# A change to a kernel

A Trainium2 kernel in Tile for eight cores. Each change is traced through the code before it is run; then its result is given, and at the end why.

## The inputs

From the reference program:

~~~python
D_MODEL = 1024
BATCH = 1
SEQ = 512
DEPTH = 1
HEAD_DIM = 64
RMS_EPS = 1e-6
DSWA_PATTERNS = ((128, 1), (512, 4), (2048, 16))
DSWA_HEADS_PER_GROUP = 4
DSWA_HEADS = len(DSWA_PATTERNS) * DSWA_HEADS_PER_GROUP
DSWA_BLOCK = 128
A_WIDTH = DSWA_HEADS * HEAD_DIM
GLA_HEADS = 4
GLA_DK = D_MODEL // 2 // GLA_HEADS
GLA_DV = D_MODEL // GLA_HEADS
GLA_GATE_RANK = 16
GLA_TAU = 16.0
GLA_CHUNK = 64
DSA_HEADS = 12
IDX_HEADS = 8
IDX_DIM = 64
IDX_TOPK = 256
DSA_QBLOCK = 128
REL_BUCKETS = 32
REL_MAX_DIST = 2048
N_BIAS_HEADS = DSWA_HEADS + DSA_HEADS
D_FF = -(-8 * D_MODEL // (3 * 256)) * 256
PLE_DIM = 256
_IN_WIDTHS = (
    A_WIDTH, A_WIDTH, A_WIDTH,
    GLA_HEADS * GLA_DK, GLA_HEADS * GLA_DK,
    GLA_HEADS * GLA_DV, GLA_HEADS * GLA_DV, GLA_GATE_RANK,
    DSA_HEADS * HEAD_DIM, HEAD_DIM, HEAD_DIM,
    IDX_HEADS * IDX_DIM, IDX_DIM, IDX_HEADS,
)
N_IN = sum(_IN_WIDTHS)
kernel_name = "hybrid_dswa_gla_dsa_gated_block"
_drawn_inputs = setup_float32
def setup_float32(seed: int = 0) -> dict:
    key = jax.random.key(0)
    ks = iter(jax.random.split(key, 32))
    def nrm(shape, scale):
        return jax.random.normal(next(ks), shape, jnp.float32) * scale
    def gain(shape):
        return 1.0 + nrm(shape, 0.05)
    D = D_MODEL
    return {
        "x": nrm((BATCH, SEQ, D), 1.0),
        "p": nrm((DEPTH, BATCH, SEQ, PLE_DIM), 1.0),
        "rel_bias": nrm((REL_BUCKETS, N_BIAS_HEADS), 0.2),
        "norm_mix": gain((DEPTH, D)),
        "w_in": nrm((DEPTH, D, N_IN), D ** -0.5),
        "qn_a": gain((DEPTH, HEAD_DIM)),
        "kn_a": gain((DEPTH, HEAD_DIM)),
        "qn_c": gain((DEPTH, HEAD_DIM)),
        "kn_c": gain((DEPTH, HEAD_DIM)),
        "w_alpha2": nrm((DEPTH, GLA_GATE_RANK, GLA_HEADS * GLA_DK), GLA_GATE_RANK ** -0.5),
        "b_alpha": nrm((DEPTH, GLA_HEADS * GLA_DK), 0.1),
        "gla_norm": gain((DEPTH, GLA_DV)),
        "w_out_a": nrm((DEPTH, DSWA_HEADS_PER_GROUP * HEAD_DIM, D), (DSWA_HEADS_PER_GROUP * HEAD_DIM) ** -0.5),
        "w_out_b": nrm((DEPTH, GLA_HEADS * GLA_DV, D), (GLA_HEADS * GLA_DV) ** -0.5),
        "w_out_c": nrm((DEPTH, DSA_HEADS * HEAD_DIM, D), (DSA_HEADS * HEAD_DIM) ** -0.5),
        "w_gate": nrm((DEPTH, D, 3 * D), D ** -0.5),
        "b_gate": nrm((DEPTH, 3 * D), 0.1),
        "w_o": nrm((DEPTH, D, D), D ** -0.5),
        "norm_ffn": gain((DEPTH, D)),
        "w_ffn_gate": nrm((DEPTH, D, D_FF), D ** -0.5),
        "w_ffn_up": nrm((DEPTH, D, D_FF), D ** -0.5),
        "w_ffn_down": nrm((DEPTH, D_FF, D), D_FF ** -0.5),
        "norm_ple": gain((DEPTH, D)),
        "w_ple_gate": nrm((DEPTH, D, D), D ** -0.5),
        "w_ple_proj": nrm((DEPTH, PLE_DIM, D), PLE_DIM ** -0.5),
    }
def setup_float32(seed=0):
    import zlib
    import numpy as np
    out = dict(_drawn_inputs(seed))
    spreads = {}
    factors = {'qn_a': 8.0,
     'kn_a': 8.0,
     'qn_c': 8.0,
     'kn_c': 8.0,
     'b_alpha': 3.862,
     'gla_norm': 3.583,
     'b_gate': 4.271,
     'norm_ple': 22.812,
     'rel_bias': 4.822}
    for name, (base, spread) in spreads.items():
        noise = np.random.default_rng([zlib.crc32(name.encode()), seed]).standard_normal(out[name].shape)
        drawn = base * np.exp(spread * noise) if base else spread * noise
        out[name] = __import__('jax').numpy.asarray(drawn.astype(out[name].dtype))
    for name, factor in factors.items():
        out[name] = (out[name] * factor).astype(out[name].dtype)
    return out
def setup_inputs():
    return {k: jnp.asarray(v).astype(jnp.bfloat16) for k, v in setup_float32(0).items()}
~~~

## The kernel

This version passes the check below. Parts that the changes do not touch are left out, as marked.

~~~python
import math
import ml_dtypes
import numpy as np
import concourse.bass as bass
from concourse import mybir
BF = mybir.dt.bfloat16
F32 = mybir.dt.float32
AF = mybir.ActivationFunctionType
ALU = mybir.AluOpType
AX = mybir.AxisListType
NEG = -1e30
GROUPS = [list(range(8))]
# ... lines 13 to 20 left out
TC0 = 0
TC1 = 1022
TC2 = 1278
TCC = 1534
TW = 2112
# ... lines 26 to 34 left out
def _onehot_tables():
# ... lines 36 to 39 left out
    cc = _onehot(d, d >= 0)
    return g0, g12, cc
def kernel(tc, ins, outs):
    nc = tc.nc
    out = outs[0]
    V, S, P, T, Y = nc.vector, nc.scalar, nc.gpsimd, nc.tensor, nc.sync
# ... lines 46 to 54 left out
    pid = Y.partition_id()
    hh = (pid >> 1).with_bounds(min_val=0, max_val=3)
    pp = (pid & 1).with_bounds(min_val=0, max_val=1)
    gpid = P.partition_id()
    gpp = (gpid & 1).with_bounds(min_val=0, max_val=1)
    x_d = ins["x"][0]
    w_in = ins["w_in"][0]
    import contextlib
    with contextlib.ExitStack() as es:
        W = es.enter_context(tc.tile_pool(name="w", bufs=1))
        R8 = es.enter_context(tc.tile_pool(name="r8", bufs=8))
        R = es.enter_context(tc.tile_pool(name="r", bufs=2))
        PS = es.enter_context(tc.tile_pool(name="ps", bufs=6, space=bass.MemoryType.PSUM))
        PT = es.enter_context(tc.tile_pool(name="pt", bufs=2, space=bass.MemoryType.PSUM))
        DR = es.enter_context(tc.tile_pool(name="dr", bufs=1, space=bass.MemoryType.DRAM))
        groups = [("wc", "wple"), ("wob", "mrD"), ("uG", "fT"), ("acc", "LC"), ("wab", "wo", "oAll"), ("wg", "wfd"),
                  ("oh", "rG"), ("tabs", "nA"), ("uTR", "wf"), ("biasC", "mF"), ("xgf", "work", "zf0"), ("bpack", "rsbA"), ("junk", "hT"),
                  ("uo", "zf2", "prs"), ("ika", "zf1", "h2"), ("xo", "qkA"), ("biasA", "mG"), ("kva", "oR"), ("iqn", "oB"), ("iqs", "vA")]
        TAGS = {n: "s%d" % i for i, g in enumerate(groups) for n in g}
        B1 = {"qin", "kin", "kend", "vB", "kendT", "attT", "sqo", "yg0", "yg1", "yg2", "GT", "sqf", "fo", "sqe", "eo", "oT"}
        B2 = set()
        def wt(shape, name, dt=BF):
            return W.tile(shape, dt, name=name, tag=TAGS.get(name, name))
        def at(shape, name, dt=BF):
            if name in B1:
                return R8.tile(shape, dt, name=name, tag="b1")
            if name in B2:
                return R.tile(shape, dt, name=name, tag="rst")
            return W.tile(shape, dt, name=name, tag=TAGS.get(name, name))
        def ps(name="ps"):
            return PS.tile([128, 512], F32, name=name, tag="ps")
        def pst(name="pst"):
            return PT.tile([128, 1024], BF, name=name, tag="pt")
        dma_log = []
        def wdma(out, in_):
            d = Y.dma_start(out=out, in_=in_)
            size = 1
            for n in out.shape:
                size *= n
            dma_log.append((d, size))
            ahead = 0
            for e, sz in reversed(dma_log[:-1]):
                ahead += sz
                if ahead >= 4 * 65536 * 2:
                    tc.add_manual_dep(d.ins, e.ins.name, mybir.DependencyInfo(mybir.DependencyClass.Sync, mybir.DependencyReason.DATA), reason="bounded queue")
                    break
        xo = wt([64, 1024], "xo")
        Y.dma_start(out=xo[:], in_=x_d[bass.ds(pid * 64, 64), :])
        cst = wt([128, 384], "cst")
        S.dma_start(out=cst[:], in_=c_cst[:, :])
        idb, jb, gm = cst[:, 0:128], cst[:, 128:256], cst[:, 256:384]
        gcol = wt([128, 3, 8], "gcol")
# ... lines 107 to 114 stand in the diff
        for hf in range(2):
            Y.dma_start(out=cm[64 * hf:64 * hf + 64, :], in_=bass.AP(c_cm, 448 - 64 * pid + 256 * hf, [[1, 64], [1, 256]]))
        oh = wt([33, TW], "oh")
        Y.dma_start(out=oh[:, TC0:TC1], in_=c_g0[:, bass.ds(2 - 2 * pp, 1022)])
        Y.dma_start(out=oh[:, TC1:TCC], in_=c_g12[:, :])
        Y.dma_start(out=oh[:, TCC:TW], in_=c_cc[:, bass.ds(448 - 64 * pid, 578)])
        rb = wt([33, 16], "rb")
        V.memset(rb[:], 0.0)
        V.memset(rb[32:33, :], 1.0)
        Y.dma_start(out=rb[0:32, 0:3], in_=ins["rel_bias"][:, 0:12].rearrange("b (g h) -> b g h", h=4)[:, :, bass.ds(hh, 1)].rearrange("b g o -> b (g o)"))
        Y.dma_start(out=rb[0:32, 3:15], in_=ins["rel_bias"][:, 12:24])
        colb = wt([128, 16], "colb")
        V.memset(colb[:], 0.0)
        def col(src, off, dst_p, c, dims, n):
# ... lines 129 to 140 stand in the diff
        wb = wab[:, 0:4096].rearrange("p (j k n) -> p j k n", j=4, k=8)
        wa = wab[:, 4096:8704].rearrange("p (k t s) -> p k t s", k=8, t=9)
        for j, off in enumerate([hh * 128 + 2304, hh * 128 + 2816, hh * 256 + pp * 128 + 3328, hh * 256 + pp * 128 + 4352]):
# ... lines 144 to 170 stand in the diff
        P.memset(onesf[:], 1.0)
        mhalf = wt([128, 1], "mhalf", F32)
        P.memset(mhalf[:], -0.5)
        scm = wt([128, 512], "scm")
        P.memset(scm[:], 1.0)
        P.memset(scm[:, 0::64], 0.0)
        iif = wt([128, 64], "iif", F32)
        P.tensor_copy(iif[0:64, :], idb[0:64, 0:64])
        P.tensor_copy(iif[64:128, :], idb[64:128, 64:128])
        iib = wt([128, 2, 128], "iib")
        P.memset(iib[:], 0.0)
        jj = wt([64, 128], "jj", F32)
# ... lines 183 to 186 left out
        colf = wt([128, 16], "colf", F32)
        V.tensor_copy(colf[:], colb[:])
        V.tensor_scalar(out=colf[:, 0:1], in0=colb[:, 0:1], scalar1=0.125, scalar2=None, op0=ALU.mult)
        V.tensor_scalar(out=colf[:, 2:3], in0=colb[:, 2:3], scalar1=0.125, scalar2=None, op0=ALU.mult)
        V.tensor_scalar(out=colf[:, 5:6], in0=colb[:, 5:6], scalar1=0.5, scalar2=None, op0=ALU.mult)
        V.tensor_scalar(out=colf[:, 7:10], in0=colb[:, 7:10], scalar1=0.5, scalar2=None, op0=ALU.mult)
        def rsqrt(out_ap, in_ap, n, scale, parts):
            tmp = R.tile([128, 16], F32, name="rsm", tag="rsm")
            V.tensor_scalar(out=tmp[0:parts, 0:n], in0=in_ap, scalar1=scale, scalar2=EPS, op0=ALU.mult, op1=ALU.add)
            P.tensor_tensor(out=out_ap, in0=tmp[0:parts, 0:n], in1=mhalf[0:parts, :].to_broadcast([parts, n]), op=ALU.pow)
        def row_bcast(rs, n, name):
            dg = R.tile([64, 4, 64], F32, name="dg_" + name, tag="dg")
            V.tensor_tensor(out=dg[:, 0:n, :], in0=iif[0:64, :].unsqueeze(1).to_broadcast([64, n, 64]), in1=rs.unsqueeze(2).to_broadcast([64, n, 64]), op=ALU.mult)
            pb = ps("pbc_" + name)
            T.matmul(pb[:, 0:64 * n], onesf[:], dg[:, 0:n, :], start=True, stop=True)
            return pb
# ... lines 203 to 205 left out
        xgf = at([128, 8, 64], "xgf", F32)
        uo = at([128, 8, 2, 64], "uo")
# ... lines 208 to 213 left out
        junk = at([64, 1024], "junk")
# ... lines 215 to 231 left out
        V.tensor_tensor(out=ikf[:], in0=pki[:, 0:64], in1=rsbI[:], op=ALU.mult)
        mI = at([128, 2, 64], "mI")
        V.tensor_copy(mI[:, 0, :], ikf[:])
        V.tensor_tensor(out=mI[:, 1, :], in0=ikf[:], in1=mI[:, 0, :], op=ALU.subtract)
        xgn = xgf[:, :, ::-1]
        uo1 = at([128, 8, 64], "uo1")
        V.tensor_tensor(out=uo1[:], in0=xgn, in1=rsbI[:].unsqueeze(1).to_broadcast([128, 8, 64]), op=ALU.mult)
# ... lines 239 to 243 left out
        ika = at([128, 8, 2, 64], "ika")
        uG = at([128, 8, 8, 64], "uG")
        alT = at([16, 8, 64], "alT")
        with tc.collective(replica_groups=GROUPS, shared_outs=[ika[:], uG[:], alT[:]], sems=3) as cc:
            sems = cc.sems
            incs = [cc.remote_dma_broadcast_einops(ika[:].rearrange("p r s c -> p r (s c)"), mI[:].rearrange("p s c -> p (s c)"), remote_sem=sems[0], repeat="R p f -> S p R f"),
                    cc.remote_dma_broadcast_einops(uG[:].rearrange("p r k c -> p r (k c)"), uo1[:].rearrange("p k c -> p (k c)"), remote_sem=sems[1], repeat="R p f -> S p R f"),
                    cc.remote_dma_broadcast_einops(alT[:], alo[:], remote_sem=sems[2], repeat="R p f -> S p R f")]
            for i, t_ in enumerate([ika, uG, alT]):
                cc.wait_inc(sems[i], incs[i], acquire=[t_[:]])
# ... lines 254 to 256 left out
        iqn = at([128, 2, 256], "iqn")
        S.copy(iqn[:, 0, :], pq[:, 0:256])
        V.tensor_tensor(out=iqn[:, 1, :], in0=pq[:, 0:256], in1=iqn[:, 0, :], op=ALU.subtract)
        iqs = at([128, 4, 2, 64], "iqs")
# ... lines 261 to 264 left out
        for k in range(8):
            for s in range(2):
                for e in range(2):
                    T.matmul(pw[64 * e:64 * e + 64, 0:8], uo[:, k, s, :], wc[:, k, 1472:1480], start=(k == 0 and s == 0), stop=(k == 7 and s == 1))
        iws = at([128, 4], "iws", F32)
        for e in range(2):
            V.tensor_copy(iws[64 * e:64 * e + 64, :], pw[64 * e:64 * e + 64, 0:8].rearrange("p (t e) -> p t e", e=2)[:, :, e])
        prr = ps("prr")
        T.matmul(prr[:, 0:1], jj[:], rso[:], start=True, stop=True)
        rsr = at([128, 2], "rsr", F32)
        V.tensor_copy(rsr[:, 0:1], prr[:, 0:1])
        V.scalar_tensor_tensor(out=rsr[:, 1:2], in0=rsr[:, 0:1], scalar=1.0 / 64, in1=rsr[:, 0:1], op0=ALU.mult, op1=ALU.mult)
        pk = ps("pk")
# ... lines 278 to 283 stand in the diff
        T.matmul(pss[0:64, 0:1], sqk[:], ones[0:64, 0:1], start=True, stop=True)
        rs2 = at([64, 1], "rs2", F32)
        V.scalar_tensor_tensor(out=rs2[:], in0=rso[:], scalar=1.0 / 64, in1=rso[:], op0=ALU.mult, op1=ALU.mult)
        rsk = at([64, 1], "rsk", F32)
        rsqrt(rsk[:], pss[0:64, 0:1], 1, rs2[:, 0:1], 64)
        V.tensor_tensor(out=rsk[:], in0=rsk[:], in1=rso[:], op=ALU.mult)
        kg = at([64, 64], "kg", F32)
        S.activation(kg[:], pk[0:64, 0:64], AF.Copy, scale=colf[0:64, 1:2])
        V.tensor_tensor(out=mk[:, 64:128], in0=pk[0:64, 64:128], in1=rsbI[0:64, :], op=ALU.mult)
        pb = row_bcast(rsk[:], 1, "k")
        V.tensor_tensor(out=mk[:, 0:64], in0=pb[0:64, 0:64], in1=kg[:], op=ALU.mult)
        kva = at([64, 8, 128], "kva")
        with tc.collective(replica_groups=GROUPS, shared_outs=[kva[:]], sems=1) as cc:
# ... lines 297 to 318 stand in the diff
        with tc.high_priority():
            cur = score[:]
            for r in range(16):
                V.max(vals[:, 8 * r + 1:8 * r + 9], cur)
                if r < 15:
                    nxt = work[:, r % 2, :]
                    V.match_replace(out=nxt, in_to_replace=vals[:, 8 * r + 1:8 * r + 9], in_values=cur, imm_value=-3e38)
# ... lines 326 to 328 left out
            S.copy(oth[64:128, :], vals[0:64, :])
# ... lines 330 to 334 left out
            V.tensor_scalar(out=selm[:], in0=score[:], scalar1=thr[:, 0:1], scalar2=NEG, op0=ALU.is_lt, op1=ALU.mult)
        tabs = at([16, TW], "tabs")
        for j in range(5):
            pb = ps("pb")
            n = min(512, TW - 512 * j)
            T.matmul(pb[0:16, 0:n], rb[:], oh[:, 512 * j:512 * j + n], start=True, stop=True)
            S.copy(tabs[:, 512 * j:512 * j + n], pb[0:16, 0:n])
        tabd = DR.tile([16, TW], BF, name="tabd")
        Y.dma_start(out=tabd[:], in_=tabs[:])
        td = tabd[:]
        def tab_ap(off, dims):
            return bass.AP(td.tensor, off + td.offset, dims)
# ... lines 347 to 357 stand in the diff
            V.tensor_copy(uT[:, k:k + 2, :].rearrange("p k (r c) -> p k r c", r=8), uG[:, :, k:k + 2, :].rearrange("p r k c -> p k r c"))
        uR = uTR[:, :, 512:768].rearrange("p k (f t) -> p k f t", f=2)
        P.tensor_copy(uR, uT.rearrange("p k (t f) -> p k f t", f=4)[:, :, bass.ds(gpp * 2, 2), :])
        def proj_all(dst, lhs):
            for k in range(8):
                T.matmul(dst, lhs(k), uG[:, :, k, :], start=(k == 0), stop=(k == 7))
        bpack = at([128, 5, 512], "bpack", F32)
        pz = ps("pz")
        T.matmul(pz[:], wa2[:], alT[:].rearrange("p r c -> p (r c)"), start=True, stop=True)
        zab = bpack[:, 0, :]
        S.activation(zab, pz[:], AF.Abs, bias=colf[:, 6:7])
        zmn = bpack[:, 1, :]
# ... lines 370 to 376 stand in the diff
        S.activation(ep, bcum, AF.Exp, scale=1.0 / 16)
        en = bpack[:, 4, :]
        S.activation(en, bcum, AF.Exp, scale=-1.0 / 16)
        pbq = ps("pbq")
        proj_all(pbq[:], lambda k: wb[:, 0, k, :])
        qin = at([128, 512], "qin")
        V.scalar_tensor_tensor(out=qin[:], in0=pbq[:], scalar=128 ** -0.5, in1=ep, op0=ALU.mult, op1=ALU.mult)
        pbk = ps("pbk")
        proj_all(pbk[:], lambda k: wb[:, 1, k, :])
# ... lines 386 to 392 stand in the diff
            for k in range(8):
                T.matmul(pv[:, a * 128:(a + 1) * 128], uT[:, k, a * 128:(a + 1) * 128], wb[:, 2, k, :], start=(k == 0), stop=(k == 7))
        S.copy(vB[:], pv[:].rearrange("p (a d) -> p a d", a=4))
        pr = ps("pbr")
        proj_all(pr[:], lambda k: wb[:, 3, k, :])
        th = bpack[:, 2, :]
# ... lines 399 to 404 stand in the diff
        sqq = at([128, 384], "sqq")
        S.activation(sqq[:], pcq[:, 0:384], AF.Square)
        pss = ps("pssq")
        for t in range(6):
            for e in range(2):
                sl = slice(64 * e, 64 * e + 64)
                T.matmul(pss[sl, t:t + 1], sqq[sl, t * 64:(t + 1) * 64], ones[sl, 0:1], start=True, stop=True)
        rsq = at([128, 6], "rsq", F32)
        rsqrt(rsq[:], pss[:, 0:6], 6, rsr[:, 1:2], 128)
        V.tensor_scalar(out=rsq[:], in0=rsq[:], scalar1=rsr[:, 0:1], scalar2=None, op0=ALU.mult)
        qT2 = at([64, 6, 2, 64], "qT2")
        for e in range(2):
            sl = slice(64 * e, 64 * e + 64)
            S.activation(qT2[:, :, e, :], pcq[sl, 0:384].rearrange("p (t q) -> p t q", t=6), AF.Copy, scale=colf[sl, 0:1])
        vC = at([128, 4, 64], "vC")
        pt = pst("pt_v")
        for a in range(8):
            pb_ = 64 * (a % 2)
            T.transpose(pt[pb_:pb_ + 64, (a // 2) * 64:(a // 2) * 64 + 64], kva[:, a, 64:128], idb[0:64, 0:64])
        S.copy(vC[:], pt[:, 0:256].rearrange("p (a d) -> p a d", a=4))
        kT = kva[:, :, 0:64]
        LC = at([128, 6, 512], "LC", F32)
        for t in range(6):
            pl = ps("plC")
# ... lines 429 to 461 stand in the diff
        wpp, wpg = wple[:, 0:2, :], wple[:, 2:10, :]
        kendT = at([128, 4, 128], "kendT")
        pt = pst("pt_ke")
        for a in range(4):
            T.transpose(pt[:, a * 128:(a + 1) * 128], kend[:, 2 * a:2 * a + 2, :], idb[:])
        S.copy(kendT[:], pt[:, 0:512].rearrange("p (a d) -> p a d", a=4))
        patt = ps("patt")
        for a in range(4):
            T.matmul(patt[:, a * 128:(a + 1) * 128], kin[:, a * 128:(a + 1) * 128], qin[:, a * 128:(a + 1) * 128], start=True, stop=True)
        attT = at([128, 4, 128], "attT")
        V.tensor_tensor(out=attT[:], in0=patt[:].rearrange("p (a d) -> p a d", a=4), in1=gm[:].unsqueeze(1).to_broadcast([128, 4, 128]), op=ALU.mult)
# ... lines 473 to 479 left out
        for n in range(1, 7):
            a, b = n // 2, n % 2
            V.scalar_tensor_tensor(out=stf[:, n, :], in0=stf[:, n - 1, :], scalar=ep[:, 64 * n + 63:64 * n + 64], in1=pkv[b][:, a * 128:(a + 1) * 128], op0=ALU.mult, op1=ALU.add)
        S.copy(stb[:], stf)
        ptq, ptk = pst("pt_aq"), pst("pt_ak")
        for r in range(2):
            T.transpose(ptq[:, r * 128:(r + 1) * 128], nA[:, 5 * r:5 * r + 2, :], jb[:])
            for i, n, m_ in ((1, 2, jb), (2, 3, idb), (3, 4, idb)):
                T.transpose(ptq[64:128, 256 * i + r * 128:256 * i + 128 + r * 128], nA[:, 5 * r + n, :], m_[:])
        for a in range(4):
            T.transpose(ptk[0:64, a * 128:(a + 1) * 128], nA[:, 10 + a, :], idb[:])
        qkA = at([128, 1024], "qkA")
        qkB = at([64, 512], "qkB")
        S.activation(qkA[:, 0:256], ptq[:, 0:256], AF.Copy, scale=colf[:, 2:3])
# ... lines 494 to 506 stand in the diff
            for b in range(2):
                n = 2 * a + b
                if n >= 1:
                    T.matmul(poT[:, n * 64:(n + 1) * 64], stb[:, n - 1, :], qin[:, n * 64:(n + 1) * 64], start=False, stop=(b == 1))
        mB = at([128, 8, 66], "mB")
        P.memset(mB[:, :, 64:66], 0.0)
        V.scalar_tensor_tensor(out=mB[:, :, 0:64], in0=poT[:].rearrange("p (s c) -> p s c", s=8), scalar=colf[:, 5:6], in1=sr.rearrange("p (s c) -> p s c", s=8), op0=ALU.mult, op1=ALU.mult)
        sqo = at([128, 512], "sqo")
        S.activation(sqo[:], poT[:], AF.Square)
# ... lines 516 to 519 left out
        V.tensor_tensor(out=mB[0:64, :, 65], in0=pss[0:64, 0:8], in1=mB[0:64, :, 64], op=ALU.subtract)
        rB = at([128, 8, 66], "rB")
        with tc.collective(replica_groups=GROUPS, shared_outs=[rB[:]], sems=1) as cc:
# ... lines 523 to 607 stand in the diff
        oC = at([128, 6, 64], "oC")
        nmC = at([128, 6], "nmC", F32)
        lC = at([128, 6], "lC", F32)
        for g in range(2):
            poC = ps("poC")
            for t in range(3 * g, 3 * g + 3):
                V.tensor_tensor_reduce(out=LC[:, t, :], in0=LC[:, t, :], in1=pm[:], scale=-1.0, scalar=3e38, op0=ALU.add, op1=ALU.min, accum_out=nmC[:, t:t + 1])
                pC = R.tile([128, 512], BF, name="pCe", tag="pAe")
                S.activation(pC[:], LC[:, t, :], AF.Exp, bias=nmC[:, t:t + 1], scale=-1.0, accum_out=lC[:, t:t + 1])
                pt = pst("pt_pC")
                for j in range(4):
                    T.transpose(pt[:, j * 128:(j + 1) * 128], pC[:, j * 128:(j + 1) * 128], idb[:])
                pTC = R.tile([128, 512], BF, name="pTC", tag="pTA")
                V.tensor_copy(pTC[:], pt[:, 0:512])
                for j in range(4):
                    T.matmul(poC[:, (t % 3) * 64:(t % 3) * 64 + 64], pTC[:, j * 128:(j + 1) * 128], vC[:, j, :], start=(j == 0), stop=(j == 3))
            gs = slice(3 * g, 3 * g + 3)
            lr = at([128, 3], "lr%d" % g, F32)
            V.reciprocal(lr[:], lC[:, gs])
            oCr = at([128, 3, 64], "oCr%d" % g)
            V.tensor_tensor(out=oCr[:], in0=poC[:, 0:192].rearrange("p (t d) -> p t d", t=3), in1=lr[:].unsqueeze(2).to_broadcast([128, 3, 64]), op=ALU.mult)
            pt = pst("pt_oC")
            for t in range(3):
                T.transpose(pt[0:64, t * 128:(t + 1) * 128], oCr[:, t, :], idb[:])
# ... lines 632 to 637 stand in the diff
            V.tensor_tensor(out=GT[:, 4 * h:4 * h + 4], in0=GAB[:, 4 * h:4 * h + 4], in1=ygc[:, 4 * h:4 * h + 4], op=ALU.add)
        ph = ps("ph")
        for f in range(8):
            for k in range(8):
                T.matmul(ph[:, f * 64:(f + 1) * 64], wo[:, k, f * 128:(f + 1) * 128], GT[:, k, :], start=(k == 0), stop=(k == 7))
        hT = at([128, 8, 64], "hT", F32)
        for h in range(2):
            sl = slice(4 * h, 4 * h + 4)
            V.tensor_tensor(out=hT[:, sl], in0=ph[:, 256 * h:256 * h + 256].rearrange("p (k c) -> p k c", k=4), in1=xoT[:, sl, ::-1], op=ALU.add)
        def row_stats(h_tile, nm_):
            sq = at([128, 8, 64], "sq" + nm_)
# ... lines 649 to 658 left out
        rsbA = at([128, 8, 64], "rsbA", F32)
        with tc.collective(replica_groups=GROUPS, shared_outs=[fT[0], fT[1], rsbA[:]], sems=3) as cc:
            sems = cc.sems
            incs = []
            for h in range(2):
                sl = slice(4 * h, 4 * h + 4)
                V.tensor_tensor(out=fo[:, sl], in0=hT[:, sl], in1=gcol[:, 1, sl].unsqueeze(2).to_broadcast([128, 4, 64]), op=ALU.mult)
                incs.append(cc.remote_dma_broadcast_einops(fT[h].rearrange("p s k c -> p s (k c)"), fo[:, sl].rearrange("p k c -> p (k c)"), remote_sem=sems[h], repeat="R p f -> S p R f"))
            pb = row_stats(hT, "f")
            rsm = at([128, 64], "rsmf", F32)
            V.tensor_scalar(out=rsm[:], in0=pb[:, 0:64], scalar1=0.5, scalar2=None, op0=ALU.mult)
            incs.append(cc.remote_dma_broadcast_einops(rsbA[:], rsm[:], remote_sem=sems[2], repeat="R p f -> S p R f"))
            cc.wait_inc(sems[0], incs[0], acquire=[fT[0]])
            cc.wait_inc(sems[1], incs[1], acquire=[fT[1]])
            cc.wait_inc(sems[2], incs[2], acquire=[rsbA[:]])
        rsv = rsbA[:].rearrange("p s c -> p (s c)")
        mF = at([128, 3, 512], "mF")
# ... lines 676 to 697 left out
        h2 = at([128, 8, 64], "h2", F32)
        with tc.collective(replica_groups=GROUPS, shared_outs=[rD[:, 0], rD[:, 1]], sems=2) as cc:
            sems = cc.sems
            incs = []
            for h in range(2):
# ... lines 703 to 711 left out
                incs.append(cc.remote_dma_broadcast_einops(rD[:, h], mD[:, h].rearrange("p s k c -> p s (k c)"), remote_sem=sems[h], rearrange="R p S f -> S p R f"))
            for h in range(2):
                cc.wait_inc(sems[h], incs[h], acquire=[rD[:, h]])
# ... lines 715 to 723 left out
        pt = pst("pt_p")
# ... lines 725 to 731 left out
        prs = at([128, 8, 64], "prs", F32)
# ... lines 733 to 735 left out
        V.tensor_scalar(out=rse[:], in0=pbe[:, 0:64], scalar1=0.5, scalar2=None, op0=ALU.mult)
        oR = at([64, 2, 512], "oR")
        oAll = at([64, 2, 8, 512], "oAll")
        with tc.collective(replica_groups=GROUPS, shared_outs=[oAll[:, 0], oAll[:, 1]], sems=2) as cc:
            sems = cc.sems
            incs = []
            for h in range(2):
# ... lines 743 to 753 left out
                pt = pst("pt_o")
# ... lines 755 to 757 left out
                incs.append(cc.remote_dma_broadcast_einops(oAll[:, h], oR[:, h, :], remote_sem=sems[h], repeat="R p f -> S p R f"))
            for h in range(2):
                cc.wait_inc(sems[h], incs[h], acquire=[oAll[:, h]])
        for h in range(2):
            Y.dma_start(out=out[0][:, 512 * h:512 * h + 512].rearrange("(s p) d -> p s d", p=64), in_=oAll[:, h])
~~~

## The check

Each version is built for the chip and then run in the instruction-level simulator with its race detector on. The run must end, and the outputs must be finite and agree with the reference within bounds. A version can fail by a data race, a semaphore race, a deadlock, NaN or inf, wrong values, a read of memory that it has not written, or a refusal by the build. The simulator fills memory that was never written with NaN and refuses most reads of bytes that still belong to an earlier tile. Tile gives a tile its slot at its first write; tiles of one tag take their slots in the order in which the code first writes them, while other ready work may be reordered; a deadlock over slots is found when the kernel is built. The race detector takes semaphore waits and drains, with what follows from them, as order. Queue order serves between TensorE's matmuls and transposes, except in the row-tile case below; on another engine it does not order a compute instruction's write after an earlier compute instruction's read, whatever the distance. It also counts as data races, when nothing orders them, two engines on one PSUM bank and 32-partition quadrant, reads included; two matmuls from different row tiles of one tiling mode into one bank and quadrant; and two Pool instructions in which different Q7 cores both read or both write the same 16 partitions, the cores being counted from each operand's start partition. A wait on an engine's compute instruction covers its earlier compute instructions. Most reads of SBUF or PSUM bytes last written under another tensor's name are refused, padding included.

## Change 1, to the kernel above

~~~diff
--- before.py
+++ after.py
@@ -107,8 +107,8 @@
         S.dma_start(out=gcol[:, 0, :], in_=bass.AP(ins["norm_mix"], 0, [[1, 128], [128, 8]]))
         wc = wt([128, 8, 1480], "wc")
         wc_src = w_in[:, 5392:6872].rearrange("(k p) n -> p k n", p=128)
-        for j in range(2):
-            Y.dma_start(out=wc[:, 4 * j:4 * j + 4, 768:1480], in_=wc_src[:, 4 * j:4 * j + 4, 768:1480])
+        for c0, c1 in ((1408, 1480), (896, 1408), (768, 896)):
+            Y.dma_start(out=wc[:, :, c0:c1], in_=wc_src[:, :, c0:c1])
         wal = wt([128, 8, 16], "wal")
         Y.dma_start(out=wal[:], in_=w_in[:, 5376:5392].rearrange("(k p) n -> p k n", p=128))
         cm = wt([128, 256], "cm")
@@ -129,12 +129,6 @@
             Y.dma_start(out=colb[dst_p:dst_p + n, c:c + 1], in_=bass.AP(src, off, dims + [[1, 1]]))
         two = [[0, 2], [1, 64]]
         col(ins["b_alpha"], hh * 128, 0, 6, [[1, 128]], 128)
-        col(ins["qn_c"], 0, 0, 0, two, 128)
-        col(ins["kn_c"], 0, 0, 1, [[1, 64]], 64)
-        col(ins["qn_a"], 0, 0, 2, two, 128)
-        col(ins["kn_a"], 0, 0, 3, two, 128)
-        col(ins["gla_norm"], pp * 128, 0, 5, [[1, 128]], 128)
-        Y.dma_start(out=colb[:, 7:10], in_=bass.AP(ins["b_gate"], pid * 384, [[1, 128], [128, 3]]))
         wa2 = wt([16, 128], "wa2")
         Y.dma_start(out=wa2[:], in_=ins["w_alpha2"][0][:, bass.ds(hh * 128, 128)])
         wab = wt([128, 8704], "wab")
@@ -144,27 +138,19 @@
             wdma(wb[:, j], w_in[:, bass.ds(off, 128)].rearrange("(k p) n -> p k n", p=128))
         for k in range(0, 8, 4):
             wdma(wc[:, k:k + 4, 0:768], wc_src[:, k:k + 4, 0:768])
+        col(ins["qn_c"], 0, 0, 0, two, 128)
+        col(ins["kn_c"], 0, 0, 1, [[1, 64]], 64)
+        col(ins["qn_a"], 0, 0, 2, two, 128)
+        col(ins["kn_a"], 0, 0, 3, two, 128)
+        col(ins["gla_norm"], pp * 128, 0, 5, [[1, 128]], 128)
+        Y.dma_start(out=colb[:, 7:10], in_=bass.AP(ins["b_gate"], pid * 384, [[1, 128], [128, 3]]))
         wa_src = w_in[:, 0:2304].rearrange("(k p) (t s) -> p k t s", p=128, s=256)
         for d, t in enumerate([0, 1, 2, 5, 4, 7, 8, 3, 6]):
             wdma(wa[:, :, d, :], wa_src[:, :, t, bass.ds(hh * 64, 64)])
-        wg = wt([128, 8, 384], "wg")
-        wg_src = ins["w_gate"][0][:, bass.ds(pid * 384, 384)].rearrange("(k p) n -> p k n", p=128)
-        for k in range(0, 8, 4):
-            wdma(wg[:, k:k + 4], wg_src[:, k:k + 4])
-        Y.dma_start(out=gcol[:, 1, :], in_=bass.AP(ins["norm_ffn"], 0, [[1, 128], [128, 8]]))
-        Y.dma_start(out=gcol[:, 2, :], in_=bass.AP(ins["norm_ple"], 0, [[1, 128], [128, 8]]))
         def wload(tile_, src, kk_, step):
             v = src.rearrange("(k p) n -> p k n", p=128)
             for k in range(0, kk_, step):
                 wdma(tile_[:, k:k + step], v[:, k:k + step])
-        wob = wt([128, 8, 1024], "wob")
-        wload(wob, ins["w_out_b"][0], 8, 2)
-        woa = wt([128, 2, 1024], "woa")
-        wload(woa, ins["w_out_a"][0], 2, 2)
-        woc = wt([128, 6, 1024], "woc")
-        wload(woc, ins["w_out_c"][0], 6, 2)
-        po = wt([64, 256], "po")
-        Y.dma_start(out=po[:], in_=ins["p"][0][0][bass.ds(pid * 64, 64), :])
         ones = wt([128, 128], "ones")
         P.memset(ones[:], 1.0)
         onesf = wt([64, 128], "onesf", F32)
@@ -278,6 +264,22 @@
         proj_own(pk[0:64, 0:64], 768, 64, rev=False)
         proj_own(pk[0:64, 64:128], 832, 64, rev=False)
         mk = at([64, 128], "mk")
+        pss_ = ps("pscore")
+        acc = at([128, 2, 512], "acc", F32)
+        for t in range(4):
+            pi = ps("pidx")
+            for s in range(2):
+                T.matmul(pi[:], iqs[:, t, :, :], ika[:, :, s, :], start=(s == 0), stop=(s == 1))
+            rl = R.tile([128, 512], F32, name="rl", tag="LA")
+            S.activation(rl[:], pi[:], AF.Relu)
+            if t == 0:
+                V.tensor_scalar(out=acc[:, 0, :], in0=rl[:], scalar1=iws[:, 0:1], scalar2=None, op0=ALU.mult)
+            else:
+                V.scalar_tensor_tensor(out=acc[:, t % 2, :], in0=rl[:], scalar=iws[:, t:t + 1], in1=acc[:, (t + 1) % 2, :], op0=ALU.mult, op1=ALU.add)
+        for hf in range(2):
+            T.matmul(pss_[64 * hf:64 * hf + 64, 0:256], iif[:], acc[:, 1, 256 * hf:256 * hf + 256], start=True, stop=True)
+        score = at([128, 256], "score", F32)
+        V.tensor_tensor(out=score[:], in0=pss_[:, 0:256], in1=cm[:], op=ALU.add)
         sqk = at([64, 64], "sqk")
         S.activation(sqk[:], pk[0:64, 0:64], AF.Square)
         pss = ps("pssk")
@@ -297,22 +299,6 @@
             (sem,) = cc.sems
             inc = cc.remote_dma_broadcast_einops(kva[:], mk[:], remote_sem=sem, repeat="R p f -> S p R f")
             cc.wait_inc(sem, inc, acquire=[kva[:]])
-        pss_ = ps("pscore")
-        acc = at([128, 2, 512], "acc", F32)
-        for t in range(4):
-            pi = ps("pidx")
-            for s in range(2):
-                T.matmul(pi[:], iqs[:, t, :, :], ika[:, :, s, :], start=(s == 0), stop=(s == 1))
-            rl = R.tile([128, 512], F32, name="rl", tag="LA")
-            S.activation(rl[:], pi[:], AF.Relu)
-            if t == 0:
-                V.tensor_scalar(out=acc[:, 0, :], in0=rl[:], scalar1=iws[:, 0:1], scalar2=None, op0=ALU.mult)
-            else:
-                V.scalar_tensor_tensor(out=acc[:, t % 2, :], in0=rl[:], scalar=iws[:, t:t + 1], in1=acc[:, (t + 1) % 2, :], op0=ALU.mult, op1=ALU.add)
-        for hf in range(2):
-            T.matmul(pss_[64 * hf:64 * hf + 64, 0:256], iif[:], acc[:, 1, 256 * hf:256 * hf + 256], start=True, stop=True)
-        score = at([128, 256], "score", F32)
-        V.tensor_tensor(out=score[:], in0=pss_[:, 0:256], in1=cm[:], op=ALU.add)
         vals = at([128, 129], "vals", F32)
         V.memset(vals[:, 0:1], 3e38)
         work = at([128, 2, 256], "work", F32)
@@ -347,11 +333,6 @@
         biasC = at([128, 6, 512], "biasC")
         for e in range(2):
             Y.dma_start(out=biasC[64 * e:64 * e + 64], in_=tab_ap((3 + e) * TW + TCC, [[1, 64], [2 * TW, 6], [1, 512]]))
-        biasA = at([128, 2, 768], "biasA")
-        for r in range(2):
-            Y.dma_start(out=biasA[:, r, 0:512], in_=tab_ap(TC0 + 1 - r, [[4, 128], [1, 512]]))
-            for g in range(2):
-                Y.dma_start(out=biasA[:, r, 512 + 128 * g:640 + 128 * g], in_=tab_ap((1 + g) * TW + TC1 + 256 * g, [[1, 128], [1, 128]]))
         uTR = at([128, 8, 768], "uTR")
         uT = uTR[:, :, 0:512]
         for k in range(0, 8, 2):
@@ -370,7 +351,7 @@
         V.tensor_scalar(out=zmn, in0=pz[:], scalar1=colf[:, 6:7], scalar2=0.0, op0=ALU.add, op1=ALU.min)
         S.activation(zab, zab, AF.Exp, scale=-1.0)
         S.activation(zab, zab, AF.Ln, bias=1.0)
-        V.tensor_tensor(out=zmn, in0=zmn, in1=zab, op=ALU.subtract)
+        P.tensor_tensor(out=zmn, in0=zmn, in1=zab, op=ALU.subtract)
         bcum = bpack[:, 2, :]
         V.tensor_tensor_scan(out=bcum, data0=scm[:], data1=zmn, initial=0.0, op0=ALU.mult, op1=ALU.add)
         ep = bpack[:, 3, :]
@@ -386,7 +367,7 @@
         kin = at([128, 512], "kin")
         V.tensor_tensor(out=kin[:], in0=pbk[:], in1=en, op=ALU.mult)
         kend = at([128, 8, 64], "kend")
-        V.tensor_tensor(out=kend[:], in0=kin[:].rearrange("p (n c) -> p n c", n=8), in1=ep[:, 63::64].unsqueeze(2).to_broadcast([128, 8, 64]), op=ALU.mult)
+        P.tensor_tensor(out=kend[:], in0=kin[:].rearrange("p (n c) -> p n c", n=8), in1=ep[:, 63::64].unsqueeze(2).to_broadcast([128, 8, 64]), op=ALU.mult)
         vB = at([128, 4, 128], "vB")
         pv = ps("pbv")
         for a in range(4):
@@ -399,6 +380,42 @@
         S.activation(th, pr[:], AF.Tanh, scale=0.5)
         sr = bpack[:, 4, :]
         V.scalar_tensor_tensor(out=sr, in0=th, scalar=1.0, in1=pr[:], op0=ALU.add, op1=ALU.mult)
+        wg = wt([128, 8, 384], "wg")
+        wg_src = ins["w_gate"][0][:, bass.ds(pid * 384, 384)].rearrange("(k p) n -> p k n", p=128)
+        for k in range(0, 8, 4):
+            wdma(wg[:, k:k + 4], wg_src[:, k:k + 4])
+        Y.dma_start(out=gcol[:, 1, :], in_=bass.AP(ins["norm_ffn"], 0, [[1, 128], [128, 8]]))
+        Y.dma_start(out=gcol[:, 2, :], in_=bass.AP(ins["norm_ple"], 0, [[1, 128], [128, 8]]))
+        biasA = at([128, 2, 768], "biasA")
+        for r in range(2):
+            Y.dma_start(out=biasA[:, r, 0:512], in_=tab_ap(TC0 + 1 - r, [[4, 128], [1, 512]]))
+            for g in range(2):
+                Y.dma_start(out=biasA[:, r, 512 + 128 * g:640 + 128 * g], in_=tab_ap((1 + g) * TW + TC1 + 256 * g, [[1, 128], [1, 128]]))
+        pA = [ps("pA0"), ps("pA1")]
+        pA4 = ps("pA4")
+        for r in range(2):
+            for k in range(8):
+                T.matmul(pA[r][:, 0:448], uR[:, k, r, :], wa[:, k, 0:7, :], start=(k == 0), stop=(k == 7))
+        for a in range(4):
+            for k in range(8):
+                T.matmul(pA4[:, a * 128:(a + 1) * 128], uT[:, k, a * 128:(a + 1) * 128], wa[:, k, 7:9, :], start=(k == 0), stop=(k == 7))
+        sqA = at([128, 14, 64], "sqA")
+        pA4v = pA4[:].rearrange("p (a t d) -> p a t d", a=4, t=2)
+        for r in range(2):
+            S.activation(sqA[:, 5 * r:5 * r + 5, :], pA[r][:, 0:320].rearrange("p (t d) -> p t d", t=5), AF.Square)
+        S.activation(sqA[:, 10:14, :], pA4v[:, :, 0, :], AF.Square)
+        ssA = at([128, 14], "ssA", F32)
+        V.tensor_reduce(out=ssA[:], in_=sqA[:], axis=AX.X, op=ALU.add)
+        rA = at([128, 14], "rA", F32)
+        rsqrt(rA[:], ssA[:], 14, 1.0 / 64, 128)
+        nA = at([128, 14, 64], "nA")
+        for r in range(2):
+            V.tensor_tensor(out=nA[:, 5 * r:5 * r + 5, :], in0=pA[r][:, 0:320].rearrange("p (t d) -> p t d", t=5), in1=rA[:, 5 * r:5 * r + 5].unsqueeze(2).to_broadcast([128, 5, 64]), op=ALU.mult)
+        V.tensor_tensor(out=nA[:, 10:14, :], in0=pA4v[:, :, 0, :], in1=rA[:, 10:14].unsqueeze(2).to_broadcast([128, 4, 64]), op=ALU.mult)
+        vA = at([128, 8, 64], "vA")
+        S.copy(vA[:, 0:4, :], pA4v[:, :, 1, :])
+        for r in range(2):
+            S.copy(vA[:, 4 + 2 * r:6 + 2 * r, :], pA[r][:, 320:448].rearrange("p (t d) -> p t d", t=2))
         pcq = ps("pcq")
         for t in range(6):
             proj_own(pcq[:, t * 64:(t + 1) * 64], t * 128, 128)
@@ -429,33 +446,29 @@
             T.matmul(pl[:], qT2[:, t, :, :], kT, start=True, stop=True)
             S.activation(LC[:, t, :], pl[:], AF.Copy, scale=rsq[:, t:t + 1])
             P.tensor_tensor(out=LC[:, t, :], in0=LC[:, t, :], in1=biasC[:, t, :], op=ALU.add)
-        pA = [ps("pA0"), ps("pA1")]
-        pA4 = ps("pA4")
-        for r in range(2):
-            for k in range(8):
-                T.matmul(pA[r][:, 0:448], uR[:, k, r, :], wa[:, k, 0:7, :], start=(k == 0), stop=(k == 7))
-        for a in range(4):
-            for k in range(8):
-                T.matmul(pA4[:, a * 128:(a + 1) * 128], uT[:, k, a * 128:(a + 1) * 128], wa[:, k, 7:9, :], start=(k == 0), stop=(k == 7))
-        sqA = at([128, 14, 64], "sqA")
-        pA4v = pA4[:].rearrange("p (a t d) -> p a t d", a=4, t=2)
-        for r in range(2):
-            S.activation(sqA[:, 5 * r:5 * r + 5, :], pA[r][:, 0:320].rearrange("p (t d) -> p t d", t=5), AF.Square)
-        S.activation(sqA[:, 10:14, :], pA4v[:, :, 0, :], AF.Square)
-        ssA = at([128, 14], "ssA", F32)
-        V.tensor_reduce(out=ssA[:], in_=sqA[:], axis=AX.X, op=ALU.add)
-        rA = at([128, 14], "rA", F32)
-        rsqrt(rA[:], ssA[:], 14, 1.0 / 64, 128)
-        nA = at([128, 14, 64], "nA")
-        for r in range(2):
-            V.tensor_tensor(out=nA[:, 5 * r:5 * r + 5, :], in0=pA[r][:, 0:320].rearrange("p (t d) -> p t d", t=5), in1=rA[:, 5 * r:5 * r + 5].unsqueeze(2).to_broadcast([128, 5, 64]), op=ALU.mult)
-        V.tensor_tensor(out=nA[:, 10:14, :], in0=pA4v[:, :, 0, :], in1=rA[:, 10:14].unsqueeze(2).to_broadcast([128, 4, 64]), op=ALU.mult)
-        vA = at([128, 8, 64], "vA")
-        S.copy(vA[:, 0:4, :], pA4v[:, :, 1, :])
-        for r in range(2):
-            S.copy(vA[:, 4 + 2 * r:6 + 2 * r, :], pA[r][:, 320:448].rearrange("p (t d) -> p t d", t=2))
+        wob = wt([128, 8, 1024], "wob")
+        wload(wob, ins["w_out_b"][0], 8, 2)
+        woa = wt([128, 2, 1024], "woa")
+        wload(woa, ins["w_out_a"][0], 2, 2)
+        woc = wt([128, 6, 1024], "woc")
+        wload(woc, ins["w_out_c"][0], 6, 2)
+        po = wt([64, 256], "po")
+        Y.dma_start(out=po[:], in_=ins["p"][0][0][bass.ds(pid * 64, 64), :])
+        mG = at([128, 8, 3, 64], "mG")
+        for j in range(3):
+            pgt = ps("pgate")
+            proj_all(pgt[:], lambda k: wg[:, k, 128 * j:128 * j + 128])
+            tg = R.tile([128, 512], BF, name="tg", tag="pTA")
+            S.activation(tg[:], pgt[:], AF.Tanh, bias=colf[:, 7 + j:8 + j], scale=0.5)
+            V.tensor_scalar(out=mG[:, :, j, :], in0=tg[:].rearrange("p (s c) -> p s c", s=8), scalar1=0.5, scalar2=0.5, op0=ALU.mult, op1=ALU.add)
         wo = wt([128, 8, 1024], "wo")
         wload(wo, ins["w_o"][0], 8, 2)
+        wf = wt([128, 2, 8, 352], "wf")
+        for j, nm_ in enumerate(["w_ffn_gate", "w_ffn_up"]):
+            wload(wf[:, j], ins[nm_][0][:, bass.ds(pid * 352, 352)], 8, 4)
+        wfd = wt([128, 3, 1024], "wfd")
+        wload(wfd, ins["w_ffn_down"][0][bass.ds(pid * 352, 256), :], 2, 2)
+        wdma(wfd[0:96, 2, :], ins["w_ffn_down"][0][bass.ds(pid * 352 + 256, 96), :])
         wple = wt([128, 10, 1024], "wple")
         wload(wple, ins["w_ple_proj"][0], 2, 2)
         wload(wple[:, 2:10], ins["w_ple_gate"][0], 8, 2)
@@ -494,13 +507,6 @@
         V.tensor_scalar(out=qkA[64:128, 256:512], in0=ptq[64:128, 256:512], scalar1=colf[64:128, 2:3], scalar2=None, op0=ALU.mult)
         S.activation(qkA[64:128, 512:1024], ptq[64:128, 512:1024], AF.Copy, scale=colf[64:128, 3:4])
         V.tensor_scalar(out=qkB[:], in0=ptk[0:64, 0:512], scalar1=colf[0:64, 3:4], scalar2=None, op0=ALU.mult)
-        mG = at([128, 8, 3, 64], "mG")
-        for j in range(3):
-            pgt = ps("pgate")
-            proj_all(pgt[:], lambda k: wg[:, k, 128 * j:128 * j + 128])
-            tg = R.tile([128, 512], BF, name="tg", tag="pTA")
-            S.activation(tg[:], pgt[:], AF.Tanh, bias=colf[:, 7 + j:8 + j], scale=0.5)
-            V.tensor_scalar(out=mG[:, :, j, :], in0=tg[:].rearrange("p (s c) -> p s c", s=8), scalar1=0.5, scalar2=0.5, op0=ALU.mult, op1=ALU.add)
         poT = ps("poT")
         for a in range(4):
             T.matmul(poT[:, a * 128:(a + 1) * 128], vB[:, a, :], attT[:, a, :], start=True, stop=False)
@@ -523,85 +529,11 @@
             (sem,) = cc.sems
             inc = cc.remote_dma_broadcast_einops(rB[:], mB[:], remote_sem=sem, rearrange="R p S f -> S p R f")
             cc.wait_inc(sem, inc, acquire=[rB[:]])
-        pg12 = ps("pg12")
-        for r in range(2):
-            rs_ = slice(r * 128, r * 128 + 128)
-            T.matmul(pg12[:, r * 256:r * 256 + 128], qkA[64:128, rs_], qkA[64:128, 768 + r * 128:896 + r * 128], start=True, stop=True)
-            T.matmul(pg12[:, r * 256 + 128:r * 256 + 256], qkA[64:128, 256 + r * 128:384 + r * 128], qkA[64:128, 512 + r * 128:640 + r * 128], start=True, stop=True)
-        lA = at([128, 2], "lA", F32)
-        pAs = []
-        for r in range(2):
-            pg0 = ps("pg0")
-            T.matmul(pg0[:], qkA[0:64, r * 128:(r + 1) * 128], qkB[:], start=True, stop=True)
-            L = R.tile([128, 768], F32, name="LA", tag="LA")
-            nm = R.tile([128, 2], F32, name="nmA", tag="nmA")
-            V.tensor_tensor_reduce(out=L[:, 0:512], in0=pg0[:], in1=biasA[:, r, 0:512], scale=-1.0, scalar=3e38, op0=ALU.add, op1=ALU.min, accum_out=nm[:, 0:1])
-            V.tensor_tensor_reduce(out=L[:, 512:768], in0=pg12[:, r * 256:(r + 1) * 256], in1=biasA[:, r, 512:768], scale=-1.0, scalar=nm[:, 0:1], op0=ALU.add, op1=ALU.min, accum_out=nm[:, 1:2])
-            pA = R.tile([128, 768], BF, name="pAe", tag="pAe")
-            S.activation(pA[:], L[:], AF.Exp, bias=nm[:, 1:2], scale=-1.0, accum_out=lA[:, r:r + 1])
-            pAs.append(pA)
         rG = at([128, 8, 3, 64], "rG")
         with tc.collective(replica_groups=GROUPS, shared_outs=[rG[:]], sems=1) as cc:
             (sem,) = cc.sems
             inc = cc.remote_dma_broadcast_einops(rG[:].rearrange("p s j c -> p s (j c)"), mG[:].rearrange("p s j c -> p s (j c)"), remote_sem=sem, rearrange="R p S f -> S p R f")
             cc.wait_inc(sem, inc, acquire=[rG[:]])
-        poA = ps("poA")
-        for r in range(2):
-            pt = pst("pt_pA")
-            for j in range(6):
-                T.transpose(pt[:, j * 128:(j + 1) * 128], pAs[r][:, j * 128:(j + 1) * 128], idb[:])
-            pTA = R.tile([128, 768], BF, name="pTA", tag="pTA")
-            S.copy(pTA[:], pt[:, 0:768])
-            vi = [0, 1, 2, 3, 4 + 2 * r, 5 + 2 * r]
-            for j in range(6):
-                T.matmul(poA[:, r * 64:r * 64 + 64], pTA[:, j * 128:(j + 1) * 128], vA[:, vi[j], :], start=(j == 0), stop=(j == 5))
-        lrA = at([128, 2], "lrA", F32)
-        V.reciprocal(lrA[:], lA[:])
-        oAr = at([128, 2, 64], "oAr")
-        V.tensor_tensor(out=oAr[:], in0=poA[:, 0:128].rearrange("p (r d) -> p r d", r=2), in1=lrA[:].unsqueeze(2).to_broadcast([128, 2, 64]), op=ALU.mult)
-        ptoA = pst("pt_oA")
-        mA = at([64, 8, 2, 16], "mA")
-        for r in range(2):
-            T.transpose(ptoA[0:64, r * 128:(r + 1) * 128], oAr[:, r, :], jb[:])
-        V.tensor_copy(mA[:], ptoA[0:64, 0:256].rearrange("p (r s t) -> p s r t", r=2, s=8))
-        rcA = at([64, 8, 32], "rcA")
-        with tc.collective(replica_groups=GROUPS, shared_outs=[rcA[:]], sems=1) as cc:
-            (sem,) = cc.sems
-            inc = cc.remote_dma_broadcast_einops(rcA[:], mA[:].rearrange("p s r t -> p s (r t)"), remote_sem=sem, rearrange="R p S f -> S p R f")
-            cc.wait_inc(sem, inc, acquire=[rcA[:]])
-        wf = wt([128, 2, 8, 352], "wf")
-        for j, nm_ in enumerate(["w_ffn_gate", "w_ffn_up"]):
-            wload(wf[:, j], ins[nm_][0][:, bass.ds(pid * 352, 352)], 8, 4)
-        wfd = wt([128, 3, 1024], "wfd")
-        wload(wfd, ins["w_ffn_down"][0][bass.ds(pid * 352, 256), :], 2, 2)
-        wdma(wfd[0:96, 2, :], ins["w_ffn_down"][0][bass.ds(pid * 352 + 256, 96), :])
-        ssB = at([64, 4], "ssB", F32)
-        rBv = rB[:].rearrange("p (h e) f -> p h e f", e=2)
-        V.tensor_reduce(out=ssB[:], in_=rBv[0:64, :, :, 64:66], axis=AX.XY, op=ALU.add)
-        rsB = at([64, 4], "rsB", F32)
-        rsqrt(rsB[:], ssB[:], 4, 1.0 / 256, 64)
-        pb = row_bcast(rsB[:], 4, "B")
-        oB = at([128, 8, 64], "oB")
-        for e in range(2):
-            V.tensor_tensor(out=oB[:].rearrange("p (h e) c -> p h e c", e=2)[:, :, e, :], in0=rBv[:, :, e, 0:64], in1=pb[:, 0:256].rearrange("p (h c) -> p h c", h=4), op=ALU.mult)
-        oA = at([128, 2, 64], "oA")
-        rAv = rcA[:].rearrange("p (h e) (r t) -> p h t e r", e=2, r=2)
-        for h in range(4):
-            S.copy(oA[64 * (h % 2):64 * (h % 2) + 64, h // 2, :].rearrange("p (t e r) -> p t e r", e=2, r=2), rAv[:, h])
-        rGv = rG[:].rearrange("p s j c -> p (s j) c")
-        def y_part(j, w_, o_, kn):
-            py = ps("py%d" % j)
-            for f in range(8):
-                for k in range(kn):
-                    T.matmul(py[:, f * 64:(f + 1) * 64], w_[:, k, f * 128:(f + 1) * 128], o_[:, k, :], start=(k == 0), stop=(k == kn - 1))
-            g = at([128, 8, 64], "yg%d" % j)
-            for h in range(2):
-                V.tensor_tensor(out=g[:, 4 * h:4 * h + 4], in0=py[:, 256 * h:256 * h + 256].rearrange("p (s c) -> p s c", s=4), in1=rGv[:, 8 * j + 4 * h:8 * j + 4 * h + 4, :], op=ALU.mult)
-            return g
-        yga = y_part(0, woa, oA, 2)
-        ygb = y_part(1, wob, oB, 8)
-        GAB = at([128, 8, 64], "GAB")
-        P.tensor_tensor(out=GAB[:], in0=yga[:], in1=ygb[:], op=ALU.add)
         pm = ps("pmask")
         for hf in range(2):
             T.matmul(pm[:, 256 * hf:256 * hf + 256], iib[:, hf, :], selm[:], start=True, stop=True)
@@ -632,6 +564,74 @@
             ptv = pt[0:64, 0:384].rearrange("p (t e q) -> p t e q", t=3, e=2)
             V.tensor_copy(oC[0:64, gs, :], ptv[:, :, 0, ::-1])
             S.copy(oC[64:128, gs, :], ptv[:, :, 1, ::-1])
+        pg12 = ps("pg12")
+        for r in range(2):
+            rs_ = slice(r * 128, r * 128 + 128)
+            T.matmul(pg12[:, r * 256:r * 256 + 128], qkA[64:128, rs_], qkA[64:128, 768 + r * 128:896 + r * 128], start=True, stop=True)
+            T.matmul(pg12[:, r * 256 + 128:r * 256 + 256], qkA[64:128, 256 + r * 128:384 + r * 128], qkA[64:128, 512 + r * 128:640 + r * 128], start=True, stop=True)
+        lA = at([128, 2], "lA", F32)
+        pAs = []
+        for r in range(2):
+            pg0 = ps("pg0")
+            T.matmul(pg0[:], qkA[0:64, r * 128:(r + 1) * 128], qkB[:], start=True, stop=True)
+            L = R.tile([128, 768], F32, name="LA", tag="LA")
+            nm = R.tile([128, 2], F32, name="nmA", tag="nmA")
+            V.tensor_tensor_reduce(out=L[:, 0:512], in0=pg0[:], in1=biasA[:, r, 0:512], scale=-1.0, scalar=3e38, op0=ALU.add, op1=ALU.min, accum_out=nm[:, 0:1])
+            V.tensor_tensor_reduce(out=L[:, 512:768], in0=pg12[:, r * 256:(r + 1) * 256], in1=biasA[:, r, 512:768], scale=-1.0, scalar=nm[:, 0:1], op0=ALU.add, op1=ALU.min, accum_out=nm[:, 1:2])
+            pA = R.tile([128, 768], BF, name="pAe", tag="pAe")
+            S.activation(pA[:], L[:], AF.Exp, bias=nm[:, 1:2], scale=-1.0, accum_out=lA[:, r:r + 1])
+            pAs.append(pA)
+        poA = ps("poA")
+        for r in range(2):
+            pt = pst("pt_pA")
+            for j in range(6):
+                T.transpose(pt[:, j * 128:(j + 1) * 128], pAs[r][:, j * 128:(j + 1) * 128], idb[:])
+            pTA = R.tile([128, 768], BF, name="pTA", tag="pTA")
+            S.copy(pTA[:], pt[:, 0:768])
+            vi = [0, 1, 2, 3, 4 + 2 * r, 5 + 2 * r]
+            for j in range(6):
+                T.matmul(poA[:, r * 64:r * 64 + 64], pTA[:, j * 128:(j + 1) * 128], vA[:, vi[j], :], start=(j == 0), stop=(j == 5))
+        lrA = at([128, 2], "lrA", F32)
+        V.reciprocal(lrA[:], lA[:])
+        oAr = at([128, 2, 64], "oAr")
+        V.tensor_tensor(out=oAr[:], in0=poA[:, 0:128].rearrange("p (r d) -> p r d", r=2), in1=lrA[:].unsqueeze(2).to_broadcast([128, 2, 64]), op=ALU.mult)
+        ptoA = pst("pt_oA")
+        mA = at([64, 8, 2, 16], "mA")
+        for r in range(2):
+            T.transpose(ptoA[0:64, r * 128:(r + 1) * 128], oAr[:, r, :], jb[:])
+        V.tensor_copy(mA[:], ptoA[0:64, 0:256].rearrange("p (r s t) -> p s r t", r=2, s=8))
+        rcA = at([64, 8, 32], "rcA")
+        with tc.collective(replica_groups=GROUPS, shared_outs=[rcA[:]], sems=1) as cc:
+            (sem,) = cc.sems
+            inc = cc.remote_dma_broadcast_einops(rcA[:], mA[:].rearrange("p s r t -> p s (r t)"), remote_sem=sem, rearrange="R p S f -> S p R f")
+            cc.wait_inc(sem, inc, acquire=[rcA[:]])
+        ssB = at([64, 4], "ssB", F32)
+        rBv = rB[:].rearrange("p (h e) f -> p h e f", e=2)
+        V.tensor_reduce(out=ssB[:], in_=rBv[0:64, :, :, 64:66], axis=AX.XY, op=ALU.add)
+        rsB = at([64, 4], "rsB", F32)
+        rsqrt(rsB[:], ssB[:], 4, 1.0 / 256, 64)
+        pb = row_bcast(rsB[:], 4, "B")
+        oB = at([128, 8, 64], "oB")
+        for e in range(2):
+            V.tensor_tensor(out=oB[:].rearrange("p (h e) c -> p h e c", e=2)[:, :, e, :], in0=rBv[:, :, e, 0:64], in1=pb[:, 0:256].rearrange("p (h c) -> p h c", h=4), op=ALU.mult)
+        oA = at([128, 2, 64], "oA")
+        rAv = rcA[:].rearrange("p (h e) (r t) -> p h t e r", e=2, r=2)
+        for h in range(4):
+            S.copy(oA[64 * (h % 2):64 * (h % 2) + 64, h // 2, :].rearrange("p (t e r) -> p t e r", e=2, r=2), rAv[:, h])
+        rGv = rG[:].rearrange("p s j c -> p (s j) c")
+        def y_part(j, w_, o_, kn):
+            py = ps("py%d" % j)
+            for f in range(8):
+                for k in range(kn):
+                    T.matmul(py[:, f * 64:(f + 1) * 64], w_[:, k, f * 128:(f + 1) * 128], o_[:, k, :], start=(k == 0), stop=(k == kn - 1))
+            g = at([128, 8, 64], "yg%d" % j)
+            for h in range(2):
+                V.tensor_tensor(out=g[:, 4 * h:4 * h + 4], in0=py[:, 256 * h:256 * h + 256].rearrange("p (s c) -> p s c", s=4), in1=rGv[:, 8 * j + 4 * h:8 * j + 4 * h + 4, :], op=ALU.mult)
+            return g
+        yga = y_part(0, woa, oA, 2)
+        ygb = y_part(1, wob, oB, 8)
+        GAB = at([128, 8, 64], "GAB")
+        P.tensor_tensor(out=GAB[:], in0=yga[:], in1=ygb[:], op=ALU.add)
         ygc = y_part(2, woc, oC, 6)
         GT = at([128, 8, 64], "GT")
         for h in range(2):
~~~

### Trace

1. Hunks in order.
 - `wc` columns 768:1480 load as three column ranges instead of two k halves.
 - Six `colb` loads move behind the `wb`/`wc` loads.
 - `wg`, `gcol` 1 and 2, `wob`, `woa`, `woc` and `po` loads leave the head.
 - The score block (`pss_`, `acc`, `pi`, `rl`, `score`) moves before `sqk`.
 - `biasA` loads leave the table section.
 - The `zmn` subtraction and `kend` product go from V to P.
 - After `sr`: `wg`, `gcol`, `biasA`, then the pA block (`pA`, `pA4`, `nA`, `vA`).
 - After `LC`: `wob`, `woa`, `woc`, `po`, the `mG` block, `wo`, `wf`, `wfd`.
 - The group A attention (`pg12`, `pg0`, `L`, `pAe`, `pTA`) with its `rcA` exchange, `oB`, `oA` and `y_part` moves behind the `oC` loop; the `rG` exchange stays ahead of `pm`.

2. `wc`: 1408:1480, 896:1408 and 768:896 cover 768 to 1480 without gap; `wdma` brings 0:768. The read at 1472:1480 is covered.

3. `colb`: `V.memset(colb[:], 0.0)` precedes all loads, and `V.tensor_copy(colf[:], colb[:])` stands after the moved ones. Names and columns are unchanged.

4. Pool operands: `zmn`, `zab`, `kin`, `ep`, `kend` are all SBUF, shapes [128,512] and [128,8,64]. The Trainium skill's PSUM page bars GpSimd from PSUM only; no PSUM operand went over.

5. Score block: `iqs`, `ika`, `iws`, `cm`, `iif` are written above the new place. `pk` and `pss_` hold two of the six "ps" slots while four `pi` rotate. `rl` rotates over the two "LA" slots. This closes at `acc[:, 1, ...]`, written last at t=3.

6. Shared slots for the moved loads. `wo` (with `wab`) follows the last `wa` matmul. `wf` (with `uTR`) follows the `uT`/`uR` reads. `nA` (with `tabs`) follows the `tabd` DMA. `vA` (with `iqs`) follows the score. `wfd` (with `wg`) follows the `pgate` matmuls. None of these has a reader of the old tile behind the new tile's write.

7. `biasA` and `mG`: the group `("biasA", "mG")` gives one tag, pool `W` has bufs=1. `biasA` is written first, after `sr`. `mG` is next, first written by `V.tensor_scalar(out=mG[:, :, j, :], in0=tg[:]...)`. The readers of `biasA` are the two `tensor_tensor_reduce` per r, which now stand behind the `oC` loop. So can those readers run ahead of `mG`?

8. In the version before, `mG` also stood ahead of them. There the readers needed only `qkA`, `qkB`, two `L`, two `nm`, and `pg12`, `pg0`, `pg0`. The "ps" tiles ahead of `pg12` (such as `pgate` and `poT`) did not use a "pTA" tile other than `tg`. Reordering of ready work therefore let `biasA` finish; `mG` followed. The old order is consistent.

9. The new order by hand. `tg` has tag "pTA", pool `R`, bufs=2. j=0 writes `tg` into slot 0, j=1 into slot 1. The reader of tg0 writes `mG`, whose slot is held by `biasA`, so tg0 and tg1 stay live. j=2 needs slot 0 back: tg2 is blocked, and its `pgt` keeps one bank.

10. The `oC` loop. `pTC = R.tile(..., tag="pTA")` is first written by `V.tensor_copy(pTC[:], pt[:, 0:512])`. In tag order it comes after tg2, so it is blocked as well. `poC` (tag "ps") has as its first write the matmul with `pTC` as operand at t=0, j=0; it is blocked behind `pTC`.

11. `pg12` is also tag "ps", and its first write now stands behind both `poC` tiles in the code. Tiles of one tag are first written in code order, so `pg12` and the two `pg0` cannot get slots before `poC`, whatever banks are free.

12. The cycle: `mG` waits for the release of `biasA`; that waits for the reduces over `pg0` and `pg12`; these wait for `poC`; that waits for `pTC0`; that waits for tg2; that waits for tg0's release; that waits for the write of `mG`. Every edge is a printed line, and none can be reordered away.

13. Does the second "ps" or "LA" slot open a way out? `L` takes both "LA" slots freely, but the cycle does not pass through "LA". Free banks do not help since order, not space, binds "ps". `wfd` and the `rG` exchange merely queue behind it.

14. Weighing: the other moves close; the slot cycle is independent of schedule and is met while slots are assigned, before any execution. The forecast is a deadlock found at the build.

Verdict before the run: it deadlocks (chance of passing: 3 in 100).

### Result

The version deadlocked.

~~~text
concourse.bass_interp.DeadlockException: Deadlock detected!
Tile mG_891 (needed by I-903, InstTensorScalarPtr from kernel.py::463) is waiting for a slot of tag 's16' of pool 'w' (bufs=1); all of that tag's slots are held by biasA_646.
Tile tg_925 (needed by I-926, InstActivation from kernel.py::462) is waiting for a slot of tag 'pTA' of pool 'r' (bufs=2); all of that tag's slots are held by tg_901, tg_913.
Tile pt_pC_1075 (needed by I-1076, InstMatmult from kernel.py::551) is waiting for a slot of tag 'pt' of pool 'pt' (bufs=2); all of that tag's slots are held by pt_pC_1047, pt_pC_1061.
Tile pCe_1112 (needed by I-1113, InstActivation from kernel.py::548) is waiting for a slot of tag 'pAe' of pool 'r' (bufs=2); all of that tag's slots are held by pCe_1073, pCe_1098.
If the tiles on a line above must be live at the same time, raise bufs= for their tag or give some of them another tag.
Core 0, ins I-927, InstTensorScalarPtr from kernel.py::463 deadlocked waiting for instruction I-926, InstActivation from kernel.py::462 to complete in instruction I-927
Core 0, ins I-1035, InstRemoteDMABroadcastHostgenTriggerAnt from kernel.py::535 deadlocked waiting for instruction I-903, InstTensorScalarPtr from kernel.py::463 to complete in instruction I-1035
Core 0, ins I-1035, InstRemoteDMABroadcastHostgenTriggerAnt from kernel.py::535 deadlocked waiting for instruction I-927, InstTensorScalarPtr from kernel.py::463 to complete in instruction I-1035
Core 0, ins I-1036, InstRemoteWaitInc from kernel.py::536 deadlocked waiting for instruction I-1035, InstRemoteDMABroadcastHostgenTriggerAnt from kernel.py::535 to complete in instruction I-1036
Core 0, ins I-1053, InstTensorCopy from kernel.py::553 deadlocked waiting for instruction I-926, InstActivation from kernel.py::462 to start in instruction I-1053
Core 0, ins I-1054, InstMatmult from kernel.py::555 deadlocked waiting for instruction I-1053, InstTensorCopy from kernel.py::553 to complete in instruction I-1054
[cut]
~~~

## Trying a fix

Steps 9 to 12 found it. I-903 is the write of mG_891, refused tag s16 by biasA_646; I-926 is the write of tg_925, refused pTA by tg_901 and tg_913. The repair gives mG a slot whose readers precede it: biasC's last reader is in the LC loop.

~~~diff
--- before.py
+++ after.py
@@ -69,6 +69,6 @@
         DR = es.enter_context(tc.tile_pool(name="dr", bufs=1, space=bass.MemoryType.DRAM))
         groups = [("wc", "wple"), ("wob", "mrD"), ("uG", "fT"), ("acc", "LC"), ("wab", "wo", "oAll"), ("wg", "wfd"),
-                  ("oh", "rG"), ("tabs", "nA"), ("uTR", "wf"), ("biasC", "mF"), ("xgf", "work", "zf0"), ("bpack", "rsbA"), ("junk", "hT"),
-                  ("uo", "zf2", "prs"), ("ika", "zf1", "h2"), ("xo", "qkA"), ("biasA", "mG"), ("kva", "oR"), ("iqn", "oB"), ("iqs", "vA")]
+                  ("oh", "rG"), ("tabs", "nA"), ("uTR", "wf"), ("biasC", "mG", "mF"), ("xgf", "work", "zf0"), ("bpack", "rsbA"), ("junk", "hT"),
+                  ("uo", "zf2", "prs"), ("ika", "zf1", "h2"), ("xo", "qkA"), ("biasA",), ("kva", "oR"), ("iqn", "oB"), ("iqs", "vA")]
         TAGS = {n: "s%d" % i for i, g in enumerate(groups) for n in g}
         B1 = {"qin", "kin", "kend", "vB", "kendT", "attT", "sqo", "yg0", "yg1", "yg2", "GT", "sqf", "fo", "sqe", "eo", "oT"}
~~~

The LC adds, biasC's last readers, stand before mG, and mG's last printed reader, the rG send, stands before mF. So the write of mG waits for nothing behind it, and tg and pTC can rotate. mG takes 3072 bytes per partition inside biasC's 6144; biasA keeps 3072, so the total does not grow. The remaining risk is a race or slot fault elsewhere in the large reorder that this deadlock hid; the printed orders show none. Chance of passing: 87 in 100.

The patched version passed the check.

The pass bears out the forecast: with `mG` behind `biasC` the build finds no deadlock, and no second fault shows; the patched version was not run on a chip. The patch cures the fault and keeps every move of the change. It adds two orders: the `mG` writes must follow the Pool adds that read `biasC`, and the `mF` writes must follow the `rG` send. The printed code shows no other pair to mend.

## Why change 1 failed

Two rules decide it, of which the second is stated with the check and the first shows in the message's `s16` and `pTA` lines: a tile of a tag whose slots are all held waits for the last readers of a tile before it, and tiles of one tag are first written in code order. In the kernel before, `mG` also waited for `biasA`, but `pg12` and both `pg0` stood ahead of every `pTC` and `poC`, so the reduces could run.

On a chip. The build stops while the instructions are being ordered, so no program exists and nothing reaches a chip.

The trace in hindsight. The forecast was right, and steps 7, 9, 10, 11 and 12 decided it. The printed part of the message shows the `s16` and `pTA` waits but no `ps` wait, so step 11 rests on the order rule.

Step 5 is false at "`pk` and `pss_` hold two of the six": `pss_` is first written by the matmuls after the t loop, so of the two only `pk` holds a bank while `pi` rotates.

Step 13 is false at "`wfd` and the `rG` exchange merely queue behind it": `wg`'s printed readers are the `pgate` matmuls, which need neither `mG` nor `tg`, so the cycle does not hold `wfd`. It does hold the `rG` send. The same step says "`L` takes both "LA" slots freely", but the first write of `L` is a reduce over `pg0`, which the cycle holds.

To carry over. When a block is moved past another, list for each shared slot the last readers of the tile that holds it. Follow their operands and the first-write order of every tag met on the way (here `ps`, then `pTA`), and check that nothing there depends on the slot's next tile being written.
